# A change to a kernel

A Trainium2 kernel in raw Bass. Each change is traced through the code before it is run; then its result is given, and at the end why.

## The inputs

From the reference program:

~~~python
D_MODEL = 2048
BATCH = 1
SEQ = 256
DEPTH = 2
DEC_BATCH = 8
DEC_SEQ = 4
PAST_LEN = 1024
PAGE_SIZE = 128
NORM_EPS = 1e-6
NEG_INF = -1e30
MIX_WIDTH = D_MODEL
D_CONV = MIX_WIDTH // 2
CONV_WIDTH = 31
GLA_HEADS = 4
GLA_DV = MIX_WIDTH // 2
GLA_DK = GLA_DV // 2
GLA_HK = GLA_DK // GLA_HEADS
GLA_HV = GLA_DV // GLA_HEADS
GLA_RANK = 16
GLA_GATE_NORM = 16.0
GLA_CHUNK = 64
D_SGU = MIX_WIDTH // 2
SGU_GROUPS = 4
SGU_GD = D_SGU // SGU_GROUPS
SGU_CHUNK = 128
ATT_HD = 64
ATT_HEADS = (MIX_WIDTH // 2) // ATT_HD
ATT_KV_HEADS = 2
ATT_REP = ATT_HEADS // ATT_KV_HEADS
ATT_WIDTH = ATT_HEADS * ATT_HD
KV_WIDTH = ATT_KV_HEADS * ATT_HD
WINDOW = 128
D_FF = ((8 * D_MODEL + 3 * 256 - 1) // (3 * 256)) * 256
IN_AB = 2 * D_CONV + 2 * GLA_DK + 2 * GLA_DV + GLA_RANK
IN_CD = 2 * D_SGU + ATT_WIDTH + 2 * KV_WIDTH
kernel_name = 'hybrid_conv_gla_sgu_swa_step'
_drawn_inputs = setup_inputs
def setup_inputs(seed: int = 0) -> dict:
    key = jax.random.key(seed)
    ks = iter(jax.random.split(key, 40))
    d = D_MODEL
    wb = min(WINDOW, PAST_LEN)
    def nrm(shape, s):
        return jax.random.normal(next(ks), shape, jnp.float32) * s
    return {
        'x_prompt': nrm((BATCH, SEQ, d), 1.0),
        'x_sample': nrm((DEC_BATCH, DEC_SEQ, d), 1.0),
        'c_prompt': nrm((BATCH, d), 1.0),
        'c_sample': nrm((DEC_BATCH, d), 1.0),
        'state_conv': nrm((DEC_BATCH, CONV_WIDTH - 1, D_CONV), 0.5),
        'state_gla': nrm((DEC_BATCH, GLA_HEADS, GLA_HK, GLA_HV), 1.0),
        'cache_k': nrm((DEC_BATCH, wb, ATT_KV_HEADS, ATT_HD), 1.0),
        'cache_v': nrm((DEC_BATCH, wb, ATT_KV_HEADS, ATT_HD), 1.0),
        'w_ada': nrm((DEPTH, d, 6 * d), 0.5 * d ** -0.5),
        'b_ada': nrm((DEPTH, 6 * d), 0.02),
        'g_mix': 1.0 + nrm((DEPTH, d), 0.05),
        'g_ffn': 1.0 + nrm((DEPTH, d), 0.05),
        'w_in_ab': nrm((d, IN_AB), d ** -0.5),
        'conv_w': nrm((CONV_WIDTH, D_CONV), CONV_WIDTH ** -0.5),
        'conv_b': nrm((D_CONV,), 0.02),
        'conv_ln_g': 1.0 + nrm((D_CONV,), 0.05),
        'conv_ln_b': nrm((D_CONV,), 0.02),
        'gla_w_gate': nrm((GLA_RANK, GLA_DK), GLA_RANK ** -0.5),
        'gla_b_gate': nrm((GLA_DK,), 0.02),
        'gla_g_norm': 1.0 + nrm((GLA_HV,), 0.05),
        'w_in_cd': nrm((d, IN_CD), d ** -0.5),
        'sgu_w': nrm((SGU_GROUPS, SGU_CHUNK, SGU_CHUNK), SGU_CHUNK ** -0.5),
        'sgu_b': 1.0 + nrm((SGU_GROUPS, SGU_CHUNK), 0.05),
        'sgu_ln_g': 1.0 + nrm((D_SGU,), 0.05),
        'sgu_ln_b': nrm((D_SGU,), 0.02),
        'att_sinks': nrm((ATT_HEADS,), 1.0),
        'w_out': nrm((DEPTH, MIX_WIDTH, d), MIX_WIDTH ** -0.5),
        'w_ffn_gate': nrm((DEPTH, d, D_FF), d ** -0.5),
        'w_ffn_up': nrm((DEPTH, d, D_FF), d ** -0.5),
        'w_ffn_down': nrm((DEPTH, D_FF, d), D_FF ** -0.5),
        'g_final': 1.0 + nrm((d,), 0.05),
    }
def setup_inputs(seed=0):
    import zlib
    import numpy as np
    out = dict(_drawn_inputs(seed))
    spreads = {}
    factors = {'g_ffn': 2.784,
     'conv_b': 8.0,
     'conv_ln_g': 6.766,
     'conv_ln_b': 23.521,
     'gla_b_gate': 6.276,
     'gla_g_norm': 7.521,
     'sgu_b': 7.628,
     'sgu_ln_b': 2.85,
     'att_sinks': 3.144}
    for name, (base, spread) in spreads.items():
        noise = np.random.default_rng([zlib.crc32(name.encode()), seed]).standard_normal(out[name].shape)
        drawn = base * np.exp(spread * noise) if base else spread * noise
        out[name] = __import__('jax').numpy.asarray(drawn.astype(out[name].dtype))
    for name, factor in factors.items():
        out[name] = (out[name] * factor).astype(out[name].dtype)
    return out
~~~

## The kernel

This version passes the check below. Parts that the changes do not touch are left out, as marked.

~~~python
from contextlib import ExitStack
import concourse.bass as bass
from concourse import mybir
import numpy as np
F32 = mybir.dt.float32
F32R = mybir.dt.float32r
U32 = mybir.dt.uint32
ALU = mybir.AluOpType
ACT = mybir.ActivationFunctionType
AX = mybir.AxisListType
P = 128
D = 2048
KT = D // P
NP_TOK = 256
NSEQ, TS = 8, 4
T = NP_TOK + NSEQ * TS
S9 = 1 + NSEQ
# ... lines 18 to 24 left out
HEADS = 4
SLOT = 2 * KT * P
ADA_N = 512
UNITS = 6 * D // ADA_N
# ... lines 29 to 37 stand in the diff
GELU_2C = 2.0 * (2.0 / np.pi) ** 0.5
GELU_K = GELU_2C * 0.044715
NEG = -1e30
SLOPES = [float(np.float32(2.0 ** (-8.0 * (h + 1) / 16))) for h in range(16)]
# ... lines 42 to 49 left out
class Seg:
    def __init__(self, kind, layer, bodies, m, first, pair0=None, at=None, group=0, ends=()):
        self.kind, self.layer, self.bodies, self.m = kind, layer, bodies, m
        self.first = first
        self.pair0 = pair0
        self.group = group
        self.steps = bodies * m
        self.pair_slots = sorted([(ls, 0) for ls in (range(self.steps) if at is None else at)] + [(ls, 1) for ls in ends])
        self.by_halves = kind == "out"
        self.ktiles = BLK // 2 if kind == "down" else KT // 2 if self.by_halves else KT
        self.k0 = KT // 2 if self.by_halves and (not group or layer == 0) else 0
        self.closes = group if kind in ("down", "out") else 0
        self.two = kind != "down"
        self.width = 2 * self.ktiles * P
        self.act_links = {"gate": 4, "gu": 4, "sgu": 4}.get(kind, 0)
        self.dve_links = {"gate": TAPS + 1, "zconv": TAPS + 1, "gu": 2, "out": 4,
                          "down": 2 if group else 4}.get(kind, 0)
def plan():
    segs, norm = [], "norm"
    segs += [Seg("gate", 0, 4, 2, 0, 0, range(1, 8)), Seg("zconv", 0, 4, 2, 8, 7),
             Seg("z", 0, 2, 2, 16, 15, group=16, ends=(1,))]
    segs += ["mix0", Seg("out", 0, 4, 2, 0, MIX_PAIRS, (1, 2, 4, 6), group=1), norm]
    for layer in range(2):
        if layer:
            segs += [Seg("kv", 1, 1, 1, 0), Seg("q", 1, 2, 2, 1), Seg("sgu", 1, 4, 2, 5), "mix1",
                     Seg("out", 1, 4, 2, 0), Seg("out", 1, 4, 2, 0, group=1), norm]
        segs += [Seg("gu", layer, 11, 2, 0, None if layer else 26),
                 Seg("down", layer, 8, 2, 0, None if layer else 48)]
# ... lines 78 to 84 stand in the diff
SEGS = [s for s in PLAN if isinstance(s, Seg)]
_n = _sig = _gel = _x = 0
_q = KT
for _s in SEGS:
    _s.n0, _s.sig0, _s.gel0, _s.q0, _s.x0 = _n, _sig, _gel, _q, _x
    _n += _s.steps
    if _s.kind in ("gate", "gu"):
# ... lines 92 to 101 left out
for _a, _b in zip(SEGS, SEGS[1:] + [None]):
    _a.next = _b
_kinds = set()
for _s in SEGS:
    _s.opens = _s.kind not in _kinds and _s.kind in ("gate", "out", "gu")
    _kinds.add(_s.kind)
    _s.unrolled = _s.pair0 is not None or _s.kind in ("q", "sgu") or _s.by_halves
    _s.peel = _s.bodies - 1 if _s.unrolled else int(_s.bodies == 2 or _s.opens or _s.kind == "out" or
                                                    _s.kind == "gu" and _s.first == 0 or
                                                    _s.kind == "down" and _s.group and not _s.layer)
RESTARTS = []
for _a, _b in zip(PLAN, PLAN[1:]):
    if _a == "norm":
        RESTARTS.append(_b.n0)
    if isinstance(_a, Seg):
        _a.norm_next = len(RESTARTS) + 1 if _b == "norm" else None
        _a.mixed_next = _b in ("mix0", "mix1")
        _a.then_wait = _a.kind != "sgu" and (not isinstance(_b, Seg) or _a.kind == "down")
# ... lines 120 to 123 left out
Q_SEG = next(s for s in SEGS if s.kind == "q")
OUT0 = next(s for s in SEGS if s.kind == "out")
DOWN0 = next(s for s in SEGS if s.kind == "down" and s.group)
OUT1 = next(s for s in SEGS if s.kind == "out" and s.layer)
OUT1B = next(s for s in SEGS if s.kind == "out" and s.layer and s.group)
SGU_SEG = next(s for s in SEGS if s.kind == "sgu")
Z_SEG = next(s for s in SEGS if s.kind == "z")
# ... lines 131 to 139 left out
GLA_A = 4 * PRE + 2 * MIX_PAIRS
# ... lines 141 to 145 left out
assert OUT0.n0 % 2 == 0
# ... lines 147 to 163 left out
class Links:
    def __init__(self, eng, sem):
        self.eng, self.sem, self.n, self.i, self.per = eng, sem, 0, None, 0
    def value(self, n):
        return n if self.i is None else self.i * self.per + n
    def mark(self, ins):
        ins.then_inc(self.sem, 1)
        self.n += 1
        return self.n
    def wait(self, n):
        self.eng.wait_ge(self.sem, self.value(n))
# ... lines 175 to 182 left out
def build(nc, t, o):
    ctx = ExitStack()
    with ctx:
        def sb(name, shape, dt=F32, stack=ctx):
            return stack.enter_context(nc.sbuf_tensor(name, shape, dt))
        sems = {}
        def sem(name):
            if name not in sems:
                sems[name] = ctx.enter_context(nc.semaphore(name))
            return sems[name]
# ... lines 193 to 226 left out
            vt1 = sb("vt1", [P, CT * P], stack=a)
        sb("aring_home", [P, 8 * ADA_N])
        vec = sb("vec", [P, NVEC])
        with ExitStack() as a:
# ... lines 231 to 236 stand in the diff
        with ExitStack() as a:
            wsp = sb("wsp", [P, 4, P], stack=a)
        sb("cond_home", [P, KT * 32])
        with ExitStack() as a:
# ... lines 241 to 246 left out
        sel2 = sb("sel2", [P, 2 * S9])
        sel = sb("sel", [P, S9])
# ... lines 249 to 256 left out
        with ExitStack() as a:
            amod = sb("amod", [P, KT, S9], stack=a)
        with ExitStack() as a:
            tile_stats = sb("tile_stats", [P, 3, CT, 6], stack=a)
        sb("amod_home", [P, KT * S9])
# ... lines 262 to 303 left out
        with ExitStack() as a:
            sb("under_side", [P, 24 * T - 8 * ADA_N], stack=a)
            side = sb("side", [P, 2, 2, 4 * ADA_N], stack=a)
# ... lines 307 to 318 left out
        amod_ready = sem("amod_ready")
        part_done, part_hi, part_split, first_hi = (sem(name) for name in ("part_done", "part_hi", "part_split", "first_hi"))
        rows_set, g_turned, g_ready, w_sums, rows_ready, bias_set = (
            sem(name) for name in ("rows_set", "g_turned", "g_ready", "w_sums", "rows_ready", "bias_set"))
        zv_turned, zv_ready, stats_ready, vn_ready, wr_ready, sguv_turned, turn_set = (
            sem(name) for name in ("zv_turned", "zv_ready", "stats_ready", "vn_ready", "wr_ready", "sguv_turned", "turn_set"))
        sel2_ready = sem("sel2_ready")
        a_hi, a_split, a_done, a_evicted, a_added = (
            sem(name) for name in ("a_hi", "a_split", "a_done", "a_evicted", "a_added"))
        last_v, upper_landed, upper_hi = sem("last_v"), sem("upper_landed"), sem("upper_hi")
# ... lines 329 to 335 stand in the diff
         cache_stored, centred, cond_landed, cond_log, cond_ready, cond_sig, cond_terms, consts_landed,
         conv_affined, conv_log, conv_ready, conv_sig, conv_stored, conv_terms, conv_y, drained, dve_links,
         e_ready, exps, gelu_arg, gelu_sq, gla_rs, gla_y, gla_yy, gsig_log, gsig_ready, gsig_terms,
         gstate_stored, half_done, hi_done, hid_hi_done, hid_ready, history_landed, history_zero, kl_ready,
# ... lines 340 to 343 left out
         scores_s_ready, sgu_mixed, sguv_stored, sig_log, sig_ready, sig_terms, sink_exp, snew_ready,
         snew_used, split_done, sq_added, sq_ready, stat_ready, state_stored, tn_ready, tn_samples,
         tok_ready, v_ln, v_turned, vmix_ready, vmix_turned, vtok1_ready, vtok1_turned, wsp_ready, x_landed,
         x_updated, y_ready, yd_ready) = (
            sem(name) for name in (
                "act_links", "act_ready", "ada_biased", "ada_cols", "ada_rows", "ada_used", "att_ready",
                "att_turned", "b_ready", "cache_stored", "centred", "cond_landed", "cond_log", "cond_ready",
# ... lines 351 to 353 left out
                "half_done", "hi_done", "hid_hi_done", "hid_ready", "history_landed", "history_zero", "kl_ready",
# ... lines 355 to 359 left out
                "sguv_stored", "sig_log", "sig_ready", "sig_terms", "sink_exp", "snew_ready", "snew_used",
# ... lines 361 to 363 left out
        src = {"gate": t["w_ab"], "zconv": t["w_ab"], "z": t["w_ab"], "kv": t["w_cd"],
               "q": t["w_cd"], "sgu": t["w_cd"], "out": t["w_out"], "gu": t["w_gu"], "down": t["w_dn"]}
        LAYER_STEPS = {"out": KT // 2, "gu": FF_T, "down": 2 * KT}
# ... lines 367 to 384 left out
            return sqb[:, q % 2]
        y_all = uext[:, :, 0:NP_TOK]
        y_all_s = uext[:, :, UW:UE].rearrange("p c (b w) -> p c b w", w=SW)[:, :, :, 0:TS]
        def pair_uses(p):
# ... lines 389 to 406 stand in the diff
            return lin(u[0], 1, u[1])
        def steps_of(seg, i, base):
            for j in range(seg.m):
                k = seg.m * base + j
                yield lin(i, seg.m, seg.n0 + k), (seg.n0 + k) % 2, lin(i, seg.m, k)
        def att_point_of(seg, ls, h):
            if seg.kind == "q" and ls:
                return 2 * (ls - 1) + h
            if seg.kind == "sgu":
                return SGU_POINTS.get((ls, h))
# ... lines 417 to 460 left out
        def opens_kernel(seg, i, base):
            return seg is SEGS[0] and i is None and base == 0
        block = ctx.enter_context(nc.Block())
        @block.sync
        def _(sp):
            def load_step(seg, n, par, ls, below=False):
                rows = src[seg.kind][bass.ds(ls + (seg.first + seg.layer * LAYER_STEPS.get(seg.kind, 0)), 1)]
# ... lines 468 to 476 left out
            def load_upper(seg):
                rows = src[seg.kind][seg.first + seg.layer * LAYER_STEPS[seg.kind]]
                for h in range(2):
                    cols = slice(h * KT * P + CT * P, (h + 1) * KT * P)
                    sp.dma_start(raw[:, seg.n0 % 2, cols], rows[:, cols]).then_inc(upper_landed, 16)
            def load_pair(p):
                before = max((q for q in range(p) if q not in SIDE_PAIRS), default=None)
                for r in range(2):
                    rows = t["w_ada"][(DOUBLES[p // 4] + r) * 4 + p % 4]
                    if p in SIDE_PAIRS:
                        sp.dma_start(unit_of(p, r), rows).then_inc(side_landed[side_of(p)], 16)
                        continue
                    sp.wait_ge(ada_used, 4 * PRE + 2 * before + 1 + r if p else 4 * PRE - 3 + r)
                    sp.dma_start(aring[:, r, :], rows).then_inc(ada_landed[r], 16)
            def load_pre(u, s):
                if not first_unit(u):
                    sp.wait_ge(ada_used, unit_no(u) * 4 + (s - 3))
                rows = t["w_ada"][bass.ds(unit_no(u) * 4 + s, 1)]
                sp.dma_start(pre_slot(s), rows.rearrange("a p n -> p (a n)")).then_inc(ring_landed[s], 16)
            def body(seg, i, base, last=False):
                for j, (n, par, ls) in enumerate(steps_of(seg, i, base)):
                    if opens_kernel(seg, i, base) and j == 0:
                        open_layer0()
                    elif j == 0 and base == 0 and i is None and seg in (OUT0, OUT1):
# ... lines 501 to 503 left out
                    elif seg.next:
                        load_step(seg.next, n + 1, 1 - par, 0, below=bool(seg.by_halves and seg.norm_next))
                    if seg.by_halves and seg.norm_next and ls == 4:
                        sp.wait_ge(a_split, KT)
                        load_upper(seg.next)
                    if seg is OUT0:
                        if ls == 0:
                            load_pair(HELD + 1)
                            sp.wait_ge(gla_y, HEADS)
                            sp.wait_ge(side_landed[1], 32)
                            load_pair(UNDER_NORM[1][1])
                        if ls == 2:
                            sp.wait_ge(ada_used, 4 * PRE + 2 * HELD + 2)
                            load_pair(UNDER_NORM[1][0])
                        if ls in (3, 5):
                            load_pair(HELD + (ls + 1) // 2)
                    else:
                        for p in (pair_at_end(seg, ls - 1), pair_of(seg, ls)):
                            if p is not None:
                                load_pair(p)
                    if seg is DOWN0 and i is None and ls in (0, 1):
                        sp.wait_ge(half_done, 2 * seg.n0)
# ... lines 526 to 533 stand in the diff
                sp.wait_ge(ada_used, 4 * PRE)
                sp.dma_start(hist[:], t["state_convT"].rearrange("p c b w -> p c (b w)")).then_inc(history_landed, 16)
                for name, place in (("gla_w_gate", wgate), ("chunk_start", chunk_start), ("causal64", causal64),
                                    ("causal_s", causal_s), ("seqmask", seqmask), ("own_rows", own_rows)):
                    sp.dma_start(place[:], t[name]).then_inc(mix0_consts, 16)
            def load_a(i):
                if i < 4:
                    sp.wait_ge(split_done, 2 * OUT0.n0)
# ... lines 542 to 545 left out
            def load_state(h):
                if h < 2:
                    sp.wait_ge(ada_used, GLA_A + h - 1)
# ... lines 549 to 551 left out
            def mix0():
# ... lines 553 to 556 left out
                for h in range(HEADS):
# ... lines 558 to 569 left out
                    if h == HEADS - 2:
                        sp.wait_ge(conv_stored, 16 * (CT + 1))
                        sp.wait_ge(a_done, 1)
                        load_pair(HELD)
# ... lines 574 to 580 left out
            def mix1():
                sp.dma_start(o["k_p"], zkv[:, 0, P:NP_TOK]).then_inc(cache_stored, 16)
                sp.dma_start(o["k_s_new"], zkv[:, 0, NP_TOK:T]).then_inc(cache_stored, 16)
                sp.wait_ge(vtok1_ready, 1)
                sp.dma_start(o["v_p"], vtok1[:, 1, :]).then_inc(cache_stored, 16)
                sp.dma_start(o["v_s_new"], vnew[:]).then_inc(cache_stored, 16)
                sp.wait_ge(kv_landed, 32)
                sp.dma_start(o["k_s_old"], kcache[:, :, TS:P]).then_inc(cache_stored, 16)
                sp.dma_start(o["v_s_old"], vcache[TS:P]).then_inc(cache_stored, 16)
            def store_values():
                sp.wait_ge(v_ln, 1)
                sp.dma_start(o["sgu_v"], v_out).then_inc(sguv_stored, 16)
            sp.dma_start(cond[:, :, 0:S9], t["cT"]).then_inc(cond_landed, 16)
# ... lines 594 to 603 left out
            for u in range(4, PRE):
# ... lines 605 to 608 left out
            for seg, after in zip(PLAN, PLAN[1:] + [None]):
# ... lines 610 to 612 left out
                if seg in ("mix0", "mix1"):
                    load_step(after, after.n0 + 1, (after.n0 + 1) % 2, 1)
                if seg == "mix0":
                    mix0()
                elif seg == "mix1":
                    mix1()
# ... lines 619 to 625 stand in the diff
                        bj = VEC["sgu_ln_b"]
                        sp.dma_start(mix_a[65:66, :], t["sgu_bT"].rearrange("a g t -> a (g t)")).then_inc(mix1_consts, 16)
                        sp.dma_start(mix_b[64:65, :].rearrange("a (j p) -> a j p", p=P),
                                     t["vec"][:, bj:bj + CT].rearrange("p j -> j p").unsqueeze(0), allow_slow_non_contiguous=True) \
# ... lines 630 to 632 left out
                    for base in range(seg.peel):
                        body(seg, None, base)
# ... lines 635 to 645 left out
            sp.wait_ge(cache_stored, 16 * 6)
            sp.wait_ge(sguv_stored, 16)
        @block.gpsimd
        def _(pool):
# ... lines 650 to 653 left out
            pool.memset(cond[:, :, S9:32], 0.0).then_inc(ones_set, 1)
# ... lines 655 to 672 left out
            for i in range(KT):
# ... lines 674 to 676 left out
                L.link(pool.tensor_tensor(rows, rows, mods[:, gate, 1:S9].unsqueeze(2).to_broadcast([P, NSEQ, TS]), ALU.mult))
# ... lines 678 to 681 left out
            pool.affine_select(out=wsp[:], in_=wsp[:], pattern=[[0, 4], [1, P]], compare_op=ALU.is_ge, fill=0.0,
                               base=0, channel_multiplier=-1).then_inc(wsp_ready, 1)
            L.link(pool.affine_select(out=wsp_s, in_=wsp_s, pattern=[[0, 4], [1, 32]], compare_op=ALU.is_ge,
                                      fill=0.0, base=0, channel_multiplier=-1))
            pool.affine_select(out=wsp_s, in_=wsp_s, pattern=[[0, 4], [-TS, NSEQ], [0, TS]],
                               compare_op=ALU.is_ge, fill=0.0, base=0, channel_multiplier=1).then_inc(wsp_ready, 1)
# ... lines 688 to 690 left out
        def _(pe):
            sets = [0]
            stats = [0]
            def half(seg, n, par, h, first, hidden=None):
# ... lines 695 to 703 left out
                for k in range(seg.ktiles):
                    kt = seg.k0 + k if seg.two else h * seg.ktiles + k
                    if first and h == 0 and seg is OUT1:
                        if k in [k0 for k0, _ in ZQ_PARTS]:
                            pe.wait_ge(act_ready, sets[0] * KT + next(k1 for k0, k1 in ZQ_PARTS if k0 == k))
                    elif first and h == 0 and seg in (OUT0, OUT1B):
# ... lines 710 to 723 left out
                mm.then_inc(half_done, 1)
            def att_scores(u):
# ... lines 726 to 740 left out
                else:
                    pe.wait_ge(drained, Q_SEG.n0 + r0 // 2 + 1)
# ... lines 743 to 749 left out
            def att_turns(u):
# ... lines 751 to 759 left out
                if u >= 6:
                    ls, h = next(at for at, p in SGU_POINTS.items() if p == u + 2)
# ... lines 762 to 799 left out
            def att_point(p):
                if 3 <= p < len(ATT) + 3:
                    att_values(p - 3)
                if p < len(ATT):
                    att_scores(p)
                if 2 <= p < len(ATT) + 2:
# ... lines 806 to 812 stand in the diff
                gj = VEC["sgu_ln_g"]
                for j in range(CT):
                    mm = pe.matmul(ps[:, 4 + j // 4, j % 4 * P:j % 4 * P + P], vec[:, gj + j:gj + j + 1].to_broadcast([P, P]),
                                   ident[:], start=True, stop=True)
# ... lines 817 to 824 left out
            def turn_values(j):
                if j < CT - 1:
                    pe.wait_ge(drained, SGU_SEG.n0 + j + 1)
# ... lines 828 to 845 left out
            def mixing(g):
                pe.wait_ge(vn_ready, g + 1)
                pe.wait_ge(wr_ready, 1)
# ... lines 849 to 862 left out
            def restart(n, par):
                pe.wait_ge(drained, n - 1)
                for k0, k1 in SETS:
                    pe.wait_ge(act_ready, sets[0] * KT + k1)
                    for h in range(2):
# ... lines 868 to 877 left out
                        if k1 == KT:
                            mm.then_inc(half_done, 1)
            def ada_slot(u, s):
# ... lines 881 to 883 left out
                for j in range(4):
                    mm = pe.matmul(ps[32 * j:32 * j + 32, ADA_BANK, :], cond[:, 4 * s + j, :],
                                   pre_slot(s)[:, j * ADA_N:(j + 1) * ADA_N], start=(s == 0), stop=(s == 3))
                mm.then_inc(ada_used, 1)
            def ada_pair(p):
                d, s = divmod(p, 4)
                if s == 0:
                    pe.wait_ge(ada_rows, PRE + d)
                if p in SIDE_PAIRS:
                    pe.wait_ge(side_landed[side_of(p)], side_bytes(p))
# ... lines 894 to 896 left out
                for j0 in (0, 2):
                    for r in range(2):
                        for j in (j0, j0 + 1):
                            rows = 32 * (2 * r + j - j0)
                            mm = pe.matmul(ps[rows:rows + 32, ADA_BANK, :], cond[:, 4 * s + j, :],
                                           unit_of(p, r)[:, j * ADA_N:(j + 1) * ADA_N], start=(s == 0 and j0 == 0),
                                           stop=(s == 3 and j0 == 2))
                        if j0 == 2:
                            mm.then_inc(ada_used, 1)
            def double_turn(d):
                pe.wait_ge(ada_rows, PRE + d + 1)
                pe.wait_ge(ada_biased, PRE + d)
                if d == 0:
                    pe.wait_ge(sel2_ready, 2)
                for q in range(4):
                    mm = pe.matmul(ps[:, SEL_BANK, 18 * q:18 * q + 18], adarow[:, q * P:(q + 1) * P], sel2[:],
                                   start=True, stop=True)
                mm.then_inc(ada_cols, 1)
            def ada_turn(u):
                pe.wait_ge(ada_rows, unit_no(u) + 1)
                if not first_unit(u):
                    pe.wait_ge(ada_biased, unit_no(u))
                for q in range(4):
                    mm = pe.matmul(ps[:, SEL_BANK, 16 * q:16 * q + S9], adarow[:, q * P:(q + 1) * P], sel[:],
# ... lines 921 to 942 left out
            def body(seg, i, base, first=False, hidden=None):
                for j, (n, par, ls) in enumerate(steps_of(seg, i, base)):
                    p = pair_of(seg, ls)
                    if opens_kernel(seg, i, base):
                        if j == 0:
# ... lines 948 to 960 stand in the diff
                        pe.wait_ge(a_evicted, KT)
                    half(seg, n, par, 0, first and j == 0, hidden if j == 0 else None)
                    if p is not None:
                        ada_pair(p)
# ... lines 965 to 989 left out
                    if ends_double(seg, ls):
                        double_turn(p // 4)
            def opening(g):
                tiles_g = range(4 * g, 4 * g + 4)
                def gate_half(h):
# ... lines 995 to 1002 left out
                    if g == 3:
                        mm.then_inc(half_done, 1)
# ... lines 1005 to 1017 left out
            def mix0():
# ... lines 1019 to 1037 left out
                pe.wait_ge(drained, Z_SEG.n0 + Z_SEG.steps)
                pe.wait_ge(rstd_ready, 2)
                for h in range(HEADS):
# ... lines 1041 to 1044 left out
                    else:
                        pe.wait_ge(ada_biased, PRE + MIX_PAIRS // 4)
# ... lines 1047 to 1125 left out
            pe.wait_ge(cond_ready, 1)
# ... lines 1127 to 1135 left out
            for u in range(4, PRE):
# ... lines 1137 to 1144 left out
            for seg, after in zip(PLAN, PLAN[1:] + [None]):
# ... lines 1146 to 1159 left out
                if (fresh or seg is OUT1B) and seg.kind != "down":
# ... lines 1161 to 1164 left out
                if seg.bodies > start:
                    if seg.unrolled:
                        for base in range(start, seg.bodies):
                            body(seg, None, base)
# ... lines 1169 to 1174 left out
        def _(act):
            L = Links(act, act_links)
            sums = [0]
            def split(seg, n, par, h):
                act.wait_ge(weights_landed[2 * par + h], (n - par) * 8 + 16)
                if seg is OUT0 and isinstance(n, int) and n == seg.n0:
# ... lines 1181 to 1183 left out
                elif not (isinstance(n, int) and n == 0):
                    act.wait_ge(half_done, n * 2 + (h - 1))
                w = seg.width // 2
                act.activation(w_hi[:, h, 0:w], raw[:, par, h * KT * P:h * KT * P + w], ACT.Copy).then_inc(hi_done, 1)
            def a_high(i):
                act.wait_ge(ring_landed[i % 4], 16 * (PRE + i // 4 + 1))
                if i < 2:
                    act.wait_ge(half_done, 2 * OUT0.n0 - 1)
# ... lines 1192 to 1205 left out
            def upper_high(seg):
# ... lines 1207 to 1210 left out
                for h in range(2):
                    cols = slice(CT * P, KT * P)
                    act.activation(w_hi[:, h, cols], raw[:, seg.next.n0 % 2, h * KT * P + CT * P:(h + 1) * KT * P], ACT.Copy) \
                        .then_inc(upper_hi, 1)
            def split_behind_restart(seg, n, par):
                act.wait_ge(part_done, RESTARTS.index(n - 1) + 1)
                high_part(seg, n, par, 0, 0, EARLY).then_inc(part_hi, 1)
                act.wait_ge(half_done, n * 2 - 1)
# ... lines 1219 to 1233 left out
            def epilogue(seg, n, par, ls, tiles=None):
                b0, b1 = ps[:, 2 * par, 0:T], ps[:, 2 * par + 1, 0:T]
                act.wait_ge(half_done, n * 2 + (1 if tiles == (0,) else 2))
# ... lines 1237 to 1240 left out
                elif seg.kind == "kv":
# ... lines 1242 to 1246 left out
                elif seg.kind in ("gate", "gu"):
# ... lines 1248 to 1251 left out
                    if seg.kind == "gu":
# ... lines 1253 to 1267 left out
                elif seg.closes:
                    for b in range(2 if seg.two else 1):
# ... lines 1270 to 1275 left out
                        act.activation(sqb[:, b if seg.two else (seg.q0 + par + seg.n0) % 2], at(x, j), ACT.Square).then_inc(sq_ready, 1)
                        if seg.layer and seg.kind == "down":
                            act.activation(at(x, j), at(x, j), ACT.Copy, scale=flat_at(vec, j + VEC["g_final"])) \
                                .then_inc(x_scaled, 1)
            def ada_copy(u):
                act.wait_ge(ada_used, unit_no(u) * 4 + 4)
# ... lines 1282 to 1284 left out
            def double_copy(d):
                act.wait_ge(ada_used, 4 * PRE + 8 * (d + 1))
                act.wait_ge(ada_cols, PRE + d)
                act.activation(adarow[:], ps[:, ADA_BANK, :], ACT.Copy).then_inc(ada_rows, 1)
# ... lines 1289 to 1316 left out
            def body(seg, i, base, last=False):
                for j, (n, par, ls) in enumerate(steps_of(seg, i, base)):
                    end = last and j == seg.m - 1
                    nxt = seg.next if end else seg
                    hurry = end and seg.then_wait
                    if seg.by_halves and seg.norm_next and ls == 6:
                        upper_high(seg)
                    if seg.by_halves and seg.norm_next and end:
                        act.wait_ge(half_done, n * 2 + 1)
                        high_part(nxt, n + 1, 1 - par, 0, 0, CT).then_inc(hi_done, 1)
                        epilogue(seg, n, par, ls, (0,))
                        act.wait_ge(half_done, n * 2 + 2)
# ... lines 1329 to 1341 left out
                    if seg.kind == "z" and ls == 1:
                        conv_squares(range(4, CT))
                    if opens_kernel(seg, i, base) and j == 0:
                        act.wait_ge(zr_done, 1)
# ... lines 1346 to 1353 stand in the diff
                            conv_silu(k)
                    if seg.kind == "z" and ls == 3:
                        for k in range(3, CT // 2 + 1):
                            conv_silu(k)
                        a_high(0)
                        a_high(1)
                        double_copy(pair_of(seg, ls) // 4)
# ... lines 1361 to 1368 left out
                    first_done = end and seg.norm_next and seg.kind == "out"
                    if first_done:
                        epilogue(seg, n, par, ls, (0,))
                    if nxt and end and seg.norm_next:
                        act.wait_ge(half_done, n * 2 + 2)
# ... lines 1374 to 1390 left out
                    if nxt and end and seg.norm_next:
# ... lines 1392 to 1399 left out
            def norm_group(k, g):
                layer, part = divmod(k, 2)
                shift = layer * 96 + part * 48
# ... lines 1403 to 1405 left out
                for b in range(k1 - k0):
                    j = k0 + b
                    ins = act.activation(tn[:, g % 2, b, 0:NP_TOK], tn[:, g % 2, b, 0:NP_TOK], ACT.Identity,
                                         scale=amod[:, j, 0:1], bias=mods[:, shift + j, 0:1])
# ... lines 1410 to 1415 stand in the diff
                def gate_terms(h):
                    act.wait_ge(la_ready, h + 1)
                    bg = VEC["gla_b_gate"] + h
                    log_terms(la_terms_of, la, bias=vec[:, bg:bg + 1]).then_inc(la_terms, 1)
# ... lines 1420 to 1432 left out
                act.wait_ge(half_done, 2 * OUT0.n0)
# ... lines 1434 to 1438 left out
                for h in range(HEADS):
# ... lines 1440 to 1456 left out
                    if last:
                        split(after, after.n0, after.n0 % 2, 0)
# ... lines 1459 to 1466 left out
                    if last:
                        split(after, after.n0, after.n0 % 2, 1)
# ... lines 1469 to 1515 left out
            def queries_high():
                act.wait_ge(half_done, 2 * OUT1.n0)
# ... lines 1518 to 1520 left out
            def values_slot(ls, end):
                if (ls, end) == (0, 0):
                    act.wait_ge(drained, SGU_SEG.n0 + CT)
# ... lines 1524 to 1529 left out
                if (ls, end) == (2, 0):
# ... lines 1531 to 1537 left out
                    act.activation(wsp_sr, mix_b[0:32, 0:P], ACT.Copy, scale=v_rstd[0:32, 2:3]).then_inc(wr_ready, 1)
# ... lines 1539 to 1546 left out
            cols = sg[:, 0, 0:KT * S9].rearrange("p (k s) -> p k s", s=S9)
            log_terms(cols, cond[:, :, 0:S9]).then_inc(cond_terms, 1)
            act.wait_ge(cond_log, 1)
# ... lines 1550 to 1554 left out
            act.wait_ge(cond_ready, 1)
# ... lines 1556 to 1574 left out
            norms = 1
            for seg, after in zip(PLAN, PLAN[1:] + [None]):
                if seg == "norm":
                    norm(norms, final=norms == 4)
                    norms += 1
                elif seg == "mix0":
                    mix0(after)
                elif seg != "mix1":
                    for base in range(seg.peel):
                        body(seg, None, base)
# ... lines 1585 to 1592 left out
        def _(dve):
# ... lines 1594 to 1607 left out
            def upper_low(seg):
                for h in range(2):
                    dve.wait_ge(upper_hi, (0 if seg is OUT0 else 2) + h + 1)
                    low_part(seg.next, seg.next.n0, seg.next.n0 % 2, h, CT, KT)
# ... lines 1612 to 1616 left out
            def resid(seg, bank, j, b, first_inc, last_inc):
                g = (seg.layer * 96 + (2 if seg.kind == "out" else 5) * KT) + j
# ... lines 1619 to 1624 left out
                m = L.mark(dve.tensor_tensor(tmp, seqs(bank[:, NP_TOK:T]),
                                             at(mods, g, 1, S9).unsqueeze(2).to_broadcast([P, NSEQ, TS]), ALU.mult))
# ... lines 1627 to 1636 left out
            def first_tile(seg, n, par, ls):
                dve.wait_ge(half_done, n * 2 + 1)
                dve.wait_ge(drained, n)
                resid(seg, ps[:, 2 * par, 0:T], ls * 2, 0, None, x_updated)
            def epilogue(seg, n, par, ls, first_done=False):
                if seg.kind in ("zconv", "z", "kv", "q"):
                    return
                b0, b1 = ps[:, 2 * par, 0:T], ps[:, 2 * par + 1, 0:T]
                dve.wait_ge(half_done, n * 2 + 2)
                dve.wait_ge(drained, n)
                if seg.kind in ("gate", "gu"):
# ... lines 1648 to 1656 left out
                    else:
                        hid = ls + (seg.sig0 - CT - (CT if seg.layer else 0))
# ... lines 1659 to 1724 left out
            def ada_bias(u):
                dve.wait_ge(ada_cols, unit_no(u) + 1)
                b = bass.ds(unit_no(u) * 4 + VEC["b_ada"], 4)
                dve.tensor_tensor(mods[:, bass.ds(unit_no(u) * 4, 4), :],
                                  ps[:, SEL_BANK, 0:64].rearrange("p (q s) -> p q s", s=16)[:, :, 0:S9],
                                  vec[:, b].unsqueeze(2).to_broadcast([P, 4, S9]), ALU.add).then_inc(ada_biased, 1)
            def double_bias(d):
                dve.wait_ge(ada_cols, PRE + d + 1)
                at0 = DOUBLES[d] * 4
                cols = ps[:, SEL_BANK, 0:72].rearrange("p (q u s) -> p u q s", q=4, s=S9)
                for r in range(2):
                    b = VEC["b_ada"] + at0 + 4 * r
                    ins = dve.tensor_tensor(mods[:, at0 + 4 * r:at0 + 4 * r + 4, :], cols[:, r],
                                            vec[:, b:b + 4].unsqueeze(2).to_broadcast([P, 4, S9]), ALU.add)
                ins.then_inc(ada_biased, 1)
            def body(seg, i, base, last=False):
                convolves = seg.kind in ("gate", "zconv", "z")
                for j, (n, par, ls) in enumerate(steps_of(seg, i, base)):
                    end = last and j == seg.m - 1
                    nxt = seg.next if end else seg
                    hurry = end and seg.then_wait
# ... lines 1746 to 1752 stand in the diff
                        low_part(nxt, n + 1, 1 - par, 0, 0, CT).then_inc(split_done, 1)
                        epilogue(seg, n, par, ls, True)
                        dve.wait_ge(hi_done, n * 2 + 4)
                        low_part(nxt, n + 1, 1 - par, 1, 0, CT).then_inc(split_done, 1)
                        continue
                    if nxt:
                        if isinstance(n, int) and n in RESTARTS:
                            split_lo_behind_restart(nxt, n + 1, 1 - par)
# ... lines 1761 to 1767 stand in the diff
                        if seg.kind == "z" and ls == 2:
                            for k in range(3):
                                conv_silu(k)
                        if seg.kind == "z" and ls == 3:
# ... lines 1772 to 1803 left out
                    if nxt and end and seg.norm_next:
                        dve.wait_ge(first_hi, 1)
                        low_part(nxt, n + 1, 1 - par, 1, 0, CT)
                        dve.wait_ge(hi_done, n * 2 + 4)
                        low_part(nxt, n + 1, 1 - par, 1, CT, KT).then_inc(split_done, 1)
                    elif nxt and hurry and not seg.mixed_next:
# ... lines 1810 to 1817 stand in the diff
                    if convolves:
                        conv_slot(n, 1)
            def scales(k, first, last):
                layer, part = divmod(k, 2)
                scale = layer * 96 + part * 48 + KT
                g = VEC["g_ffn" if part else "g_mix"] + KT * layer
                dve.scalar_tensor_tensor(amod[:, first:last, :], mods[:, scale + first:scale + last, :], 1.0,
                                         vec[:, g + first:g + last].unsqueeze(2).to_broadcast([P, last - first, S9]),
# ... lines 1826 to 1834 left out
            def samples(k, g):
                layer, part = divmod(k, 2)
                shift = layer * 96 + part * 48
# ... lines 1838 to 1843 left out
                L.link(dve.tensor_tensor(cols, cols, amod[:, js, 1:S9].unsqueeze(3).to_broadcast([P, n, NSEQ, TS]), ALU.mult))
                dve.tensor_tensor(cols, cols, mods[:, shift + k0:shift + k1, 1:S9].unsqueeze(3)
# ... lines 1846 to 1904 left out
            def mix0(after):
# ... lines 1906 to 1929 left out
                dve.wait_ge(half_done, 2 * (Z_SEG.n0 + Z_SEG.steps))
# ... lines 1931 to 1933 left out
                dve.wait_ge(drained, Z_SEG.n0 + Z_SEG.steps)
# ... lines 1935 to 1938 left out
                for h in range(HEADS):
# ... lines 1940 to 1968 left out
                    else:
                        split_lo(after, after.n0, after.n0 % 2, 0)
# ... lines 1971 to 1997 left out
                    else:
                        split_lo(after, after.n0, after.n0 % 2, 1)
# ... lines 2000 to 2068 left out
            def gather_samples():
                dve.wait_ge(drained, Q_SEG.n0 + Q_SEG.steps)
# ... lines 2071 to 2112 left out
            cols = sg[:, 0, 0:KT * S9].rearrange("p (k s) -> p k s", s=S9)
            dve.wait_ge(cond_terms, 1)
            dve.scalar_tensor_tensor(cols, cond[:, :, 0:S9], 0.0, cols, ALU.min, ALU.subtract).then_inc(cond_log, 1)
            dve.wait_ge(cond_sig, 1)
            dve.tensor_tensor(cond[:, :, 0:S9], cond[:, :, 0:S9], cols, ALU.mult).then_inc(cond_ready, 1)
            dve.wait_ge(consts_landed, 48)
            L.link(dve.memset(sel2[:], 0.0))
            for r in range(2):
                rows = slice(64 * r, 64 * r + 64)
                dve.tensor_copy(sel2[rows, S9 * r:S9 * r + S9], sel[rows]).then_inc(sel2_ready, 1)
# ... lines 2123 to 2133 left out
            for g in range(4):
                ada_bias((None, 4 + g))
                dve.wait_ge(ada_biased, 5 + g)
# ... lines 2137 to 2140 left out
                    split_lo(SEGS[0], 0, 0, 0)
                    split_lo(SEGS[0], 0, 0, 1)
                if g < 2:
                    scaled(0, g + 2)
# ... lines 2145 to 2151 stand in the diff
                    norm(norms, final=norms == 4)
                    norms += 1
                elif seg == "mix0":
                    mix0(after)
                elif seg != "mix1":
                    if seg.kind == "kv":
                        dve.memset(mix_b[ROWS, :], 1.0).then_inc(rows_set, 1)
                    for base in range(seg.peel):
                        body(seg, None, base)
# ... lines 2161 to 2174 left out
def kernel(**inputs):
# ... lines 2176 to 2181 left out
    f["cT"] = np.concatenate([a["c_prompt"], a["c_sample"]]).T.reshape(KT, P, S9).transpose(1, 0, 2)
# ... lines 2183 to 2191 left out
    u, v, q, kv = tiles(cd[:, 0:CT * P]), tiles(cd[:, CT * P:q0]), tiles(q), tiles(cd[:, kv0:])
    f["w_cd"] = np.concatenate([paired(kv[0:1], kv[1:2]), paired(q[0::2], q[1::2]), paired(u, v)])
# ... lines 2194 to 2211 left out
    f["sel"] = np.tile(np.eye(32, S9), (4, 1))
# ... lines 2213 to 2259 left out
~~~

## The check

Each version is built for the chip and then run in the instruction-level simulator with its race detector on. The run must end, and the outputs must be finite and agree with the reference within bounds. A version can fail by a data race, a semaphore race, a deadlock, NaN or inf, wrong values, a read of memory that it has not written, or a refusal by the build. The simulator fills memory that was never written with NaN and refuses most reads of bytes that still belong to an earlier tile.

## Change 1, to the kernel above

~~~diff
--- before.py
+++ after.py
@@ -29,9 +29,9 @@
 PRE = 8
 PAIRS = 80
 MIX_PAIRS = 20
-UNDER_NORM = {1: (24, 25), 2: (77, 78, 79)}
+UNDER_NORM = {1: (24, 25), 2: (73, 74, 75), 3: (76, 77, 78, 79)}
 HELD = MIX_PAIRS
-SIDE_PAIRS = HELD, 24, 25, 77, 78
+SIDE_PAIRS = HELD, 24, 25, 73, 74, 76, 77, 78
 DOUBLES = [8, 10, 16, 18, 12, 14] + list(range(20, 48, 2))
 KEYS = P + NSEQ * TS
 EPS = 1e-6
@@ -78,7 +78,7 @@
         if layer:
             segs += [Seg("gu", 1, 11, 2, 22)]
         else:
-            segs += [Seg("gu", 0, 7, 2, 22, 64, range(1, 14)), Seg("gu", 0, 4, 2, 36)]
+            segs += [Seg("gu", 0, 7, 2, 22, 64, range(1, 10)), Seg("gu", 0, 4, 2, 36)]
         segs += [Seg("down", layer, 8, 2, 16, group=1), norm]
     return segs
 PLAN = plan()
@@ -231,6 +231,7 @@
             mods = sb("mods", [P, 2 * 96, S9], stack=a)
         with ExitStack() as a:
             g_high = sb("g_high", [P, 512], stack=a)
+            cond_kept = sb("cond_kept", [P, KT, S9], stack=a)
         sb("mods_home", [P, 2 * 96 * S9])
         with ExitStack() as a:
             cond = sb("cond", [P, KT, 32], stack=a)
@@ -329,7 +330,7 @@
         zr_landed, zr_hi_done, zr_split, zr_done, zr_drained = (sem(name) for name in zr_hist)
         weights_landed = [sem(f"weights_landed{i}") for i in range(4)]
         ada_landed = [sem("ada_landed0"), sem("ada_landed1")]
-        side_landed = {k: sem(f"side_landed{k}") for k in UNDER_NORM}
+        side_landed = {k: sem(f"side_landed{k}") for k in (1, 2)}
         ring_landed = [sem(f"ring_landed{s}") for s in range(4)]
         y_stored, x_scaled = sem("y_stored"), sem("x_scaled")
         (act_links, act_ready, ada_biased, ada_cols, ada_rows, ada_used, att_ready, att_turned, b_ready,
@@ -389,18 +390,21 @@
             return p + 1 - sum(q < p for q in SIDE_PAIRS) + (HEADS // 2 if p >= MIX_PAIRS else 0)
         def unit_of(p, r):
             n = 4 * ADA_N
-            if p == HELD or p in UNDER_NORM[1]:
-                return side[:, 0 if p == UNDER_NORM[1][1] else 1, r]
+            if p == HELD or p in UNDER_NORM[1] + UNDER_NORM[3][1:3]:
+                return side[:, 0 if p in (UNDER_NORM[1][1], UNDER_NORM[3][2]) else 1, r]
             if p in SIDE_PAIRS:
                 at0 = 0 if p == UNDER_NORM[2][0] else KT * T - n
                 return (free_hi, free_lo)[r][:, at0:at0 + n]
             return aring[:, r, :]
         def side_of(p):
-            return 1 if p == HELD else next(k for k in UNDER_NORM if p in UNDER_NORM[k])
+            return 1 if p <= UNDER_NORM[1][1] else 2
         def side_bytes(p):
-            return {HELD: 32, 24: 96, 25: 96}.get(p, 64)
+            return {HELD: 32, 24: 96, 25: 96, 73: 64, 74: 64}.get(p, 160)
         def norm_pairs(seg):
             return UNDER_NORM.get(RESTARTS.index(seg.n0) + 1, ()) if seg.n0 in RESTARTS else ()
+        def last_double(seg, ls):
+            pairs = norm_pairs(seg)
+            return pairs[-1] // 4 if ls == 0 and pairs and pairs[-1] % 4 == 3 else None
         def first_unit(u):
             return u[0] is None and u[1] == 0
         def unit_no(u):
@@ -526,8 +530,16 @@
                         load_pair(UNDER_NORM[2][ls])
                         if ls:
                             load_pair(UNDER_NORM[2][2])
-                    if seg is OUT1B and i is None and base == 0 and j == 1:
+                    if seg is OUT1B and ls == 1:
                         store_values()
+                    if seg is OUT1B and ls == 2:
+                        sp.wait_ge(half_done, 2 * seg.n0)
+                        load_pair(UNDER_NORM[3][0])
+                        load_pair(UNDER_NORM[3][3])
+                        sp.wait_ge(sguv_stored, 16)
+                        sp.wait_ge(cache_stored, 16 * 6)
+                        for p in UNDER_NORM[3][1:3]:
+                            load_pair(p)
             def open_layer0():
                 sp.wait_ge(zr_split, 2)
                 load_step(SEGS[0], 1, 1, 1)
@@ -619,7 +631,8 @@
                 elif seg != "norm":
                     if seg.kind == "q":
                         sp.wait_ge(rows_set, 1)
-                        sp.wait_ge(ada_used, 4 * PRE + 2 * PAIRS)
+                        sp.wait_ge(ada_used, 4 * PRE + 2 * UNDER_NORM[3][0])
+                        sp.wait_ge(cond_log, 2)
                         for name, place in (("dist", dist[:]), ("bias_s", bias_s[:]), ("sinks", sinks[:]), ("sgu_wT", wsp[:]),
                                             ("sgu_wsT", wsp_s)):
                             sp.dma_start(place, t[name]).then_inc(mix1_consts, 16)
@@ -806,7 +819,7 @@
                     att_turns(p - 2)
             def new_values():
                 pe.wait_ge(drained, Q_SEG.n0)
-                pe.wait_ge(ada_biased, PRE + PAIRS // 4)
+                pe.wait_ge(ada_biased, PRE + PAIRS // 4 - 1)
                 for c in range(2):
                     pe.transpose(ps[:, 6, c * P:(c + 1) * P], zkv[:, 1, c * P:(c + 1) * P], ident[:])
                 pe.transpose(ps[0:32, 6, 256:384], zkv[:, 1, NP_TOK:T], ident[:]).then_inc(vtok1_turned, 1)
@@ -948,13 +961,15 @@
                             continue
                         pe.wait_ge(zr_drained, 1)
                     if first and n in RESTARTS:
+                        if seg.kind == "gu" and seg.layer:
+                            pe.wait_ge(cond_ready, 2)
                         for q in norm_pairs(seg):
                             ada_pair(q)
                         if p is not None:
                             ada_pair(p)
                         restart(n, par)
-                        if seg.kind == "kv" and norm_pairs(seg):
-                            double_turn(PAIRS // 4 - 1)
+                        if last_double(seg, ls) is not None:
+                            double_turn(last_double(seg, ls))
                         continue
                     if seg is OUT0 and ls == 1:
                         pe.wait_ge(gla_y, HEADS)
@@ -1346,8 +1361,8 @@
                         act.activation(zr[:], ps[0:16, ZR_BANK, 0:T], ACT.Copy).then_inc(zr_drained, 1)
                     if ends_double(seg, ls) and not (seg.kind == "z" and end):
                         double_copy(pair_of(seg, ls) // 4)
-                    if seg.kind == "kv":
-                        double_copy(PAIRS // 4 - 1)
+                    if i is None and base == 0 and last_double(seg, ls) is not None:
+                        double_copy(last_double(seg, ls))
                     if seg.kind == "z" and ls == 2:
                         act.wait_ge(conv_affined, 2)
                         for k in range(3):
@@ -1410,6 +1425,8 @@
                 L.link(ins)
                 if k == 2 and g in (0, 2):
                     act.wait_ge(ada_used, 4 * PRE + 2 * UNDER_NORM[2][g // 2] + 2)
+                if k == 3 and g == 2:
+                    act.wait_ge(ada_used, 4 * PRE + 2 * UNDER_NORM[3][0] + 2)
                 act.wait_ge(tn_samples, set_no(k, g) + 1)
                 act.activation(act_hi[:, k0:k1, :], tn[:, g % 2, 0:k1 - k0], ACT.Copy).then_inc(nhi_done, 1)
             def mix0(after):
@@ -1746,7 +1763,7 @@
                     if seg.by_halves and seg.norm_next and ls == 6:
                         upper_low(seg)
                     if seg.by_halves and seg.norm_next and end:
-                        dve.wait_ge(ada_biased, PRE + (4 if seg.norm_next == 1 else 20))
+                        dve.wait_ge(ada_biased, PRE + (4 if seg.norm_next == 1 else 19))
                         scales(seg.norm_next, 0, KT)
                         first_tile(seg, n, par, ls)
                         dve.wait_ge(hi_done, n * 2 + 3)
@@ -1761,7 +1778,7 @@
                         elif not (nxt is OUT0 and end):
                             split_lo(nxt, n + 1, 1 - par, 0)
                         if end and seg.norm_next:
-                            dve.wait_ge(ada_biased, PRE + {1: 4, 2: 19}.get(seg.norm_next, 20))
+                            dve.wait_ge(ada_biased, PRE + {1: 4, 2: 18}.get(seg.norm_next, 20))
                             scales(seg.norm_next, 0, KT)
                             if seg.kind == "out":
                                 first_tile(seg, n, par, ls)
@@ -1810,8 +1827,15 @@
                         split_lo(nxt, n + 1, 1 - par, 1)
                     if ends_double(seg, ls):
                         double_bias(pair_of(seg, ls) // 4)
+                    if i is None and base == 0 and last_double(seg, ls) is not None:
+                        double_bias(last_double(seg, ls))
                     if seg.kind == "kv":
-                        double_bias(PAIRS // 4 - 1)
+                        dve.tensor_copy(cond_kept[:], cond[:, :, 0:S9]).then_inc(cond_log, 1)
+                    if seg is OUT1B and ls == 1:
+                        dve.wait_ge(cond_log, 2)
+                        dve.wait_ge(wr_ready, 1)
+                        dve.memset(cond[:, :, S9:32], 0.0)
+                        dve.tensor_copy(cond[:, :, 0:S9], cond_kept[:]).then_inc(cond_ready, 1)
                     if opens_kernel(seg, i, base) and j == 0:
                         dve.wait_ge(drained, n + 1)
                         dve.wait_ge(history_zero, 1 + CT)
@@ -2145,7 +2169,7 @@
             norms = 1
             for seg, after in zip(PLAN, PLAN[1:] + [None]):
                 if seg == "norm":
-                    dve.wait_ge(ada_biased, PRE + {1: 6, 2: 19}.get(norms, 20))
+                    dve.wait_ge(ada_biased, PRE + {1: 6, 2: 18, 3: 19}.get(norms, 20))
                     if norms == 3:
                         dve.wait_ge(sguv_stored, 16)
                         dve.wait_ge(cache_stored, 16 * 6)
~~~

### Trace

1. Hunks in order.
- `UNDER_NORM` and `SIDE_PAIRS`: 73-75 go under norm 2, 76-79 under norm 3; side pairs become 20, 24, 25, 73, 74, 76, 77, 78.
- gu0's second segment: pairs at `range(1, 10)`.
- `cond_kept` [P,16,9] beside `g_high`, inside the bytes of `mods`.
- `side_landed` keys (1, 2).
- `unit_of`, `side_of`, `side_bytes`; new `last_double`.
- SP: OUT1B ls 1 and ls 2; the "q" loads wait on `ada_used` and `cond_log`.
- PE: `new_values` count, `cond_ready` 2, `double_turn(last_double)`.
- ACT: `double_copy(last_double)`, a norm-3 wait at g 2.
- DVE: lower `ada_biased` counts, `double_bias`, save and restore of `cond`.

2. Pair cover. Steps 1..9 of gu0 carry 64..72. Norm 2 carries 73, 74, 75, and norm 3 carries 76..79. All 80 pairs occur once, in order. Double 18 is 72..75 and double 19 is 76..79.

3. Which mods tiles come late? `DOUBLES[18]` = 44, giving tiles 176..183; `DOUBLES[19]` = 46, giving 184..191. Layer 1's ffn gate is 96+80..96+95 = 176..191, so only that gate is delayed. Norm 3 needs shift 144..159 and scale 160..175, the latter from doubles 16 and 17. The waits PRE+18 at norm 2 and PRE+19 at OUT1B and norm 3 cover these and can be met: doubles 0..17 end at pair 71 in gu0, and 18 ends at kv. Resid with tiles 176..191 comes only in the last down.

4. Does `last_double` fire once, in the same places? RESTARTS holds gu0, kv and gu1. For gu0 the last pair is 25, and 25%4 = 1, so None. For kv 75%4 = 3, so 18. For gu1 79%4 = 3, so 19. gu1 has `peel` 1 (`first == 0`), so its base 0 is traced with i None. kv has one body and peel 0; the lines that trace its remaining body are left out, but its only possible base is 0. Gu1's later bodies cannot repeat it.

5. Counts for double 19. `double_copy(19)` waits `ada_used` 32+160 = 192 and `ada_cols` 8+19 = 27. PE issues pairs 76..79 before `restart`, reaching 192. `double_turn(19)` waits `ada_rows` 28 (that ACT copy) and `ada_biased` 27 (double 18). `double_bias(19)` waits `ada_cols` 28. ACT needs only halves finished in the restart; PE needs ACT; DVE needs PE. No cycle appears.

6. Landing counts. `side_landed[2]` gets 32 per pair: 64 after 73 and 74, and 160 after 76, 77 and 78. The waits are exactly 64 and 160, full totals, so partial DMA completions cannot satisfy them. Pairs 75 and 79 use `aring`: for 75 `before` is 72, for 79 it is 75. `pair_uses(79)` has 80 - 8 = 72 aring pairs plus 2, in agreement with the load order.

7. Saving `cond`. `cond_kept` starts at float 512 of the mods bytes and ends at 656, inside tiles 56..72. These are layer 0's ffn shift and scale, dead once norm 1 is over. The sum 512+144 = 656 is below 1728, so the home does not grow. Layer 0's gate, 80..95, is clear of it. DVE copies at kv and takes `cond_log` to 2; only DVE increments it. SP loads `wsp` over the same 512 floats only after `sp.wait_ge(cond_log, 2)` and `ada_used` 32+152 = 184, which is pair 75 finished. Both readers of `cond` are covered.

8. Restoring `cond`. At OUT1B ls 1 DVE waits `cond_log` 2 for its own write, and `wr_ready` 1. Could PE still read `wsp`? The step's epilogue waits `half_done` n*2+2, and the tiles OUT1B consumes are the mixing results, so PE's mixing and its earlier reads of `wsp` lie behind. The call to that epilogue is in lines left out. The memset of columns 9..31 precedes the copy on the same in-order engine, and `cond_ready` 2 sits on the later one. PE's `pe.wait_ge(cond_ready, 2)` therefore sees all 32 columns.

9. Pair 76's bytes. `unit_of` gives `free_hi`/`free_lo` from 4608-2048 = 2560 to 4608, tiles 8.9..16. OUT1 has k0 = 8 and reads tiles 8..15; OUT1B has k0 = 0 and reads 0..7. SP waits `half_done` 2*OUT1B.n0, so OUT1 is complete. On the far side, ACT at k 3, g 2 waits `ada_used` 32+152+2 = 186, pair 76 consumed, before `act_hi` is written there. Norm 2 guards 74 at the same offset in the same way.

10. Are `aring` (pair 79) and `side` (77, 78) free at OUT1B ls 2? `vt1` lies under `aring_home`. `side` also waits for `sguv_stored` 16 and 96 of `cache_stored`; `aring` does not. PE's mixing reads must be over. SP has first issued the load for ls 3, which reuses the raw slot of ls 1. ACT's split of ls 1 waits for `half_done` of OUT1B's first half, after mixing. The wait inside `load_step` and the remaining layout of aring's home are left out, so an output tile there cannot be excluded; nothing printed shows one.

11. Can SP stall? `store_values` is issued at ls 1, before the ls 2 wait; `v_ln` belongs to DVE's work in OUT1. The six cache stores were issued in mix1. Both waits end.

12. Later read of gate tiles 184..191. DVE writes them in gu1 ls 0; resid comes in the closing down, after splits signalled by DVE, consumed by PE and answered by `half_done`. The chain orders it. Pool's gate multiply has its waits left out. `sel2` and `vec` are plain allocations and survive to gu1.

13. PSUM and the moved `new_values` wait. PRE+19 means double 18 has been read from SEL_BANK before `new_values` rewrites banks 4 and 5. By gu1, the attention and mixing readers of such banks precede OUT1B's inputs, which PE has consumed.

14. Weighing. The counts, bytes and orders printed agree. The riskiest new access is the write of `cond` over `wsp`, closed by `dve.wait_ge(wr_ready, 1)` and the epilogue's `half_done`; next is pair 79 into `aring`, partly resting on unseen lines. The forecast is a pass, with a race over aliased bytes the likeliest failure.

Verdict before the run: it passes the check (chance of passing: 77 in 100).

### Result

The version passed the check. It also gave the right result on a Trainium2 chip.

## Why change 1 passed

A near version deadlocked:

~~~text
DeadlockException: Deadlock detected!
simulate(): machine quiescent with 8 timeline(s) still parked — deadlock:
  Core 0: DVE waits for an instruction of its own.
  The program has branches, so an instruction said to be still to come may never run.
  Core 0: DVE is stuck at I-20561 (EventSemaphore, just before kernel.py:1857): ada_biased (Sem148) is 26 and must be >= 27. DVE I-20614 (TensorTensor, kernel.py:1754) would add 1, but comes 36 instructions after this wait, on the same engine; 1 more instruction would add to it.
[cut]
~~~

From that version to this one:

~~~diff
--- before.py
+++ after.py
@@ -2170,5 +2170,5 @@
             for seg, after in zip(PLAN, PLAN[1:] + [None]):
                 if seg == "norm":
-                    dve.wait_ge(ada_biased, PRE + {1: 6, 2: 19}.get(norms, 20))
+                    dve.wait_ge(ada_biased, PRE + {1: 6, 2: 18, 3: 19}.get(norms, 20))
                     if norms == 3:
                         dve.wait_ge(sguv_stored, 16)
~~~

The tightest place is DVE's own queue. Its bias for double 18 now stands in the kv step and its bias for double 19 in gu1's first step, each behind the norm that precedes that segment. A norm may therefore demand only doubles already biased: 18 before norm 2 (pairs up to 71, within gu0) and 19 before norm 3. The line that keeps this is `dve.wait_ge(ada_biased, PRE + {1: 6, 2: 18, 3: 19}.get(norms, 20))`, giving 26 and 27.

The near version had `{1: 6, 2: 19}`, so norm 2 asked for 8 + 19 = 27. Its message shows exactly that: `ada_biased` is 26 and must be >= 27, and the next increment, I-20614, comes 36 instructions later on the same engine. That instruction is likely double 18's `double_bias`, and the one further increment double 19's. Its default of 20 would also have made norm 3 wait for 28, before gu1 supplies it (not run).

The lower counts are sound because doubles 18 and 19 fill only tiles 176 to 191, layer 1's ffn gate, which neither norm reads. The rule comes from the code and the message: an in-order queue cannot wait for its own later increment.

The trace in hindsight. The forecast was right. Step 3 decided it: it matched PRE+18 and PRE+19 to doubles finished before each norm and showed that only the late gate is delayed. Step 5 did the same for double 19's chain. The run contradicted no step, but steps 3 and 12 go too far in placing the resid on tiles 176 to 191 only in the last (closing) down: `"down": 2 if group else 4` gives layer 1's first down 4 DVE links, as many as "out", so that down likely reads the gate too. It still follows gu1's first step, where double 19 is biased, so the verdict is not affected.

Steps 4, 8, 10 and 12 rested partly on left-out lines: the trace of kv's only body, the DVE epilogue call, the rest of aring's home and Pool's waits. The pass settles these in the simulator, and the chip gave the right result. On step 10's doubt about PE's mixing, the printed `sp.wait_ge(half_done, 2 * seg.n0)` before pair 79's load puts OUT1's halves in the past. Whether it by itself covers the mixing, which waits for `wr_ready` from ACT's `values_slot`, rests on the mixing's place in PE's queue, which is left out.

To carry over. When a change moves work that increments a semaphore to a later segment, recount every wait on that semaphore that the same engine issues before the new place, and check that the data behind the lowered count is not yet needed.
